# A change to a kernel

A Trainium2 kernel in raw Bass. Each change is traced through the code before it is run; then its result is given, and at the end why.

## The inputs

From the reference program:

~~~python
D_MODEL = 2048
BATCH = 1
SEQ = 256
DEPTH = 2
CHUNK = 64
N_MIXERS = 2
N_ATTN_LAYERS = (DEPTH + 1) // 2
N_GLA_LAYERS = DEPTH // 2
DIFF_HEAD_DIM = 128
DIFF_HEADS = D_MODEL // (2 * DIFF_HEAD_DIM)
Q_BLOCK = 128
GLA_HEADS = 4
GLA_KEY_DIM = D_MODEL // 2
GLA_VAL_DIM = D_MODEL
GLA_DK = GLA_KEY_DIM // GLA_HEADS
GLA_DV = GLA_VAL_DIM // GLA_HEADS
GLA_GATE_RANK = 16
GLA_GATE_TAU = 16.0
D_FF = 4 * D_MODEL
DN_ALPHA = (2.0 * DEPTH) ** 0.25
DN_BETA = (8.0 * DEPTH) ** -0.25
LN_EPS = 1e-5
RMS_EPS = 1e-6
kernel_name = "hybrid_diffattn_gla_deepnorm_encoder"
_drawn_inputs = setup_inputs
def setup_inputs(seed: int = 0) -> dict:
    key = jax.random.key(seed)
    ks = jax.random.split(key, 20)
    D = D_MODEL
    NA, NG = N_ATTN_LAYERS, N_GLA_LAYERS
    def nrm(k, shape, scale):
        return jax.random.normal(k, shape, jnp.float32) * scale
    x = nrm(ks[0], (BATCH, SEQ, D), 1.0)
    qk_cols = 4 * DIFF_HEADS * DIFF_HEAD_DIM
    v_cols = 2 * DIFF_HEADS * DIFF_HEAD_DIM
    attn_w_qkv = jnp.concatenate(
        [nrm(ks[1], (NA, D, qk_cols), D ** -0.5),
         nrm(ks[2], (NA, D, v_cols), D ** -0.5 * DN_BETA)], axis=-1)
    attn_w_o = nrm(ks[3], (NA, v_cols, D), v_cols ** -0.5 * DN_BETA)
    attn_lambda = nrm(ks[4], (NA, 4, DIFF_HEAD_DIM), 0.1)
    attn_subln = 1.0 + nrm(ks[5], (NA, 2 * DIFF_HEAD_DIM), 0.01)
    gla_w_in = jnp.concatenate(
        [nrm(ks[6], (NG, D, 2 * GLA_KEY_DIM), D ** -0.5),
         nrm(ks[7], (NG, D, GLA_VAL_DIM), D ** -0.5 * DN_BETA),
         nrm(ks[8], (NG, D, GLA_VAL_DIM), D ** -0.5),
         nrm(ks[9], (NG, D, GLA_GATE_RANK), D ** -0.5)], axis=-1)
    gla_w_gk2 = nrm(ks[10], (NG, GLA_GATE_RANK, GLA_KEY_DIM), GLA_GATE_RANK ** -0.5)
    gla_b_gk = nrm(ks[11], (NG, GLA_KEY_DIM), 0.01)
    gla_norm = 1.0 + nrm(ks[12], (NG, GLA_DV), 0.01)
    gla_w_o = nrm(ks[13], (NG, GLA_VAL_DIM, D), GLA_VAL_DIM ** -0.5 * DN_BETA)
    mlp_w1 = nrm(ks[14], (DEPTH, D, D_FF), D ** -0.5 * DN_BETA)
    mlp_w2 = nrm(ks[15], (DEPTH, D_FF, D), D_FF ** -0.5 * DN_BETA)
    ln_g = 1.0 + nrm(ks[16], (DEPTH, 2, D), 0.01)
    ln_b = nrm(ks[17], (DEPTH, 2, D), 0.01)
    return {"x": x,
            "attn_w_qkv": attn_w_qkv, "attn_w_o": attn_w_o,
            "attn_lambda": attn_lambda, "attn_subln": attn_subln,
            "gla_w_in": gla_w_in, "gla_w_gk2": gla_w_gk2, "gla_b_gk": gla_b_gk,
            "gla_norm": gla_norm, "gla_w_o": gla_w_o,
            "mlp_w1": mlp_w1, "mlp_w2": mlp_w2,
            "ln_g": ln_g, "ln_b": ln_b}
def setup_inputs(seed=0):
    import zlib
    import numpy as np
    out = dict(_drawn_inputs(seed))
    spreads = {}
    factors = {'attn_subln': 8.0, 'gla_b_gk': 8.0, 'gla_norm': 8.0, 'ln_g': 2.692, 'ln_b': 2.732}
    for name, (base, spread) in spreads.items():
        noise = np.random.default_rng([zlib.crc32(name.encode()), seed]).standard_normal(out[name].shape)
        drawn = base * np.exp(spread * noise) if base else spread * noise
        out[name] = __import__('jax').numpy.asarray(drawn.astype(out[name].dtype))
    for name, factor in factors.items():
        out[name] = (out[name] * factor).astype(out[name].dtype)
    return out
~~~

## The kernel

This version passes the check below. Parts that the changes do not touch are left out, as marked.

~~~python
import math
from contextlib import ExitStack
import concourse.bass as bass
from concourse import mybir
F32 = mybir.dt.float32
F32R = mybir.dt.float32r
ALU = mybir.AluOpType
ACT = mybir.ActivationFunctionType
AX_X = mybir.AxisListType.X
P = 128
D = 2048
SEQ = 256
TB = SEQ // P
KT = D // P
COLS = 512
TILES = 4
KPT = KT // TILES
QUARTERS = D // COLS
DEPTH = 2
FF = 4 * D
CHUNKS = FF // D
CHUNK = 64
N_CHUNKS = SEQ // CHUNK
HEADS = 8
DH = 128
PAIRS = HEADS // 2
LAM_INIT = 0.8 - 0.6 * math.exp(-0.3 * 0)
Q_SCALE = DH ** -0.5
MASKED = -3.0e38
GLA_HEADS = 4
KEY = D // 2
DK = KEY // GLA_HEADS
DKT = DK // P
DV = D // GLA_HEADS
RANK = 16
TAU = 16.0
GLA_Q_SCALE = DK ** -0.5
ALPHA = (2.0 * DEPTH) ** 0.25
LN_EPS = 1e-5
RMS_EPS = 1e-6
G_WO = 3 * PAIRS
G_MLP = [G_WO + QUARTERS, 0]
G_GLA = G_MLP[0] + 8 * CHUNKS
G_VR = G_GLA + 4
G_GWO = G_VR + 2 * GLA_HEADS
G_MLP[1] = G_GWO + QUARTERS
N_GROUPS = G_MLP[1] + 8 * CHUNKS
COLS_MLP = [2 * PAIRS, 2 * PAIRS + 4 * CHUNKS + 4]
COLS_GLA = 2 * PAIRS + 4 * CHUNKS
RES_MLP = [QUARTERS, 2 * QUARTERS + 4 * CHUNKS]
RES_GWO = QUARTERS + 4 * CHUNKS
ROWS_WO = PAIRS
ROWS_MLP = [ROWS_WO + QUARTERS, 0]
ROWS_VR = ROWS_MLP[0] + 4 * CHUNKS
ROWS_GWO = ROWS_VR + 2 * GLA_HEADS
ROWS_MLP[1] = ROWS_GWO + QUARTERS
LN_BANKS = (5, 6, 7)
def build(nc, x, attn_w_qkv, attn_w_o, attn_lambda, attn_subln, gla_w_in, gla_w_gk2, gla_b_gk,
          gla_norm, gla_w_o, mlp_w1, mlp_w2, ln_g, ln_b, out):
    ctx = ExitStack()
    with ctx:
        def sb(name, shape, dt=F32):
            return ctx.enter_context(nc.sbuf_tensor(name, shape, dt))
        def sem(name):
            return ctx.enter_context(nc.semaphore(name))
        raw = sb("raw", [P, TILES, KPT, COLS])
        hi = sb("hi", [P, TILES, KPT, COLS], F32R)
        lo = sb("lo", [P, TILES, KPT, COLS], F32R)
        X = sb("X", [P, KT, 2, SEQ], F32R)
# ... lines 70 to 73 left out
        F = nc.alloc_sbuf_tensor_at("F", [P, KT, 2, SEQ], F32R, offset=f_at)
        G = nc.alloc_sbuf_tensor_at("G", [P, GLA_HEADS, DKT, 4, SEQ], F32, offset=f_at)
        G_QD, G_KI, G_D, G_R = range(4)
# ... lines 77 to 95 left out
        def part(at, *dims):
            n = math.prod(dims)
            v = work[:, at:at + n]
            if len(dims) == 1:
                return v
            names = "abc"[:len(dims)]
            return v.rearrange(f"p ({' '.join(names)}) -> p {' '.join(names)}",
                               **{k: d for k, d in zip(names, dims)})
# ... lines 104 to 135 left out
        ps = ctx.enter_context(nc.psum_tensor("ps", [P, 8, COLS], F32))
# ... lines 137 to 145 left out
        lo_ready = sem("lo_ready")
        w_used = sem("w_used")
# ... lines 148 to 157 left out
        x_lo = sem("x_lo")
# ... lines 159 to 215 left out
        w_go = gla_w_o[0].rearrange("(t p) n -> p t n", p=P)
        w_1 = [mlp_w1[m].rearrange("(t p) n -> p t n", p=P) for m in range(DEPTH)]
        w_2 = [mlp_w2[m].rearrange("(t p) n -> p t n", p=P) for m in range(DEPTH)]
        x_rows = x[0].rearrange("(t p) n -> p t n", p=P)
        out_rows = out[0].rearrange("(t p) n -> p t n", p=P)
        def blk(t):
            return slice(t * P, (t + 1) * P)
        def place(L, i):
            return (i % TB, i // TB) if L == 0 else (i // QUARTERS, i % QUARTERS)
        def x_needed(L, j):
            return 2 * j + 2 if L == 0 else 8 * L + QUARTERS + j + 1
        block = ctx.enter_context(nc.Block())
        @block.sync
        def _(sp):
            def load_group(g, w, col, row=0):
                for j in range(TILES):
                    sp.wait_ge(lo_ready, 4 * g + j - 3)
                    sp.dma_start(raw[:, j], w[:, bass.ds(row + KPT * j, KPT), bass.ds(col, COLS)]
                                 ).then_inc(raw_full[j], 16)
            for q in range(QUARTERS):
                c = slice(q * COLS, (q + 1) * COLS)
                for t in range(TB):
                    sp.dma_start(res[:, t, c], x_rows[:, t, c]).then_inc(x_loaded[q], 16)
                sp.dma_start(raw[:, q], w_qkv[:, KPT * q:KPT * (q + 1), 0:COLS]).then_inc(raw_full[q], 16)
            load_group(1, w_qkv, D)
            with sp.Fori(0, PAIRS - 1) as c:
                load_group(3 * c + 2, w_qkv, 2 * D + COLS * c)
                load_group(3 * c + 3, w_qkv, COLS * c + COLS)
                load_group(3 * c + 4, w_qkv, COLS * c + (D + COLS))
            load_group(3 * PAIRS - 1, w_qkv, 2 * D + COLS * (PAIRS - 1))
            with sp.Fori(0, QUARTERS) as q:
                load_group(q + G_WO, w_o, COLS * q)
            def load_mlp(m):
                with sp.Fori(0, CHUNKS) as ch:
                    with sp.Fori(0, QUARTERS) as q:
                        load_group(8 * ch + q + G_MLP[m], w_1[m], D * ch + COLS * q)
                    with sp.Fori(0, QUARTERS) as q:
                        load_group(8 * ch + q + (G_MLP[m] + 4), w_2[m], COLS * q, KT * ch)
            load_mlp(0)
            with sp.Fori(0, 4) as q:
                load_group(q + G_GLA, w_in, COLS * q)
            with sp.Fori(0, GLA_HEADS) as h:
                load_group(2 * h + G_VR, w_in, COLS * h + 2 * KEY)
                load_group(2 * h + (G_VR + 1), w_in, COLS * h + (2 * KEY + D))
            with sp.Fori(0, QUARTERS) as q:
                load_group(q + G_GWO, w_go, COLS * q)
            load_mlp(1)
            for i in range(TB * QUARTERS):
                t, q = place(4, i)
                c = slice(q * COLS, (q + 1) * COLS)
                sp.wait_ge(ln_quarter, 8 * 3 + i + 1)
                sp.dma_start(out_rows[:, t, c], res[:, t, c]).then_inc(out_stored, 16)
            sp.wait_ge(out_stored, 16 * TB * QUARTERS)
        @block.gpsimd
        def _(pool):
            def load_gb(layer, i):
                for n, src in enumerate((ln_g, ln_b)):
                    pool.dma_start(ln_gb[:, n, :], src[layer, i].partition_broadcast(P)).then_inc(gb_loaded, 16)
            def scale_residual(L):
                for i in range(TB * QUARTERS):
                    t, q = place(L, i)
                    pool.wait_ge(ln_turned, 8 * L + i + 1)
                    r = res[:, t, q * COLS:(q + 1) * COLS]
                    pool.tensor_scalar(r, r, ALPHA, None, ALU.mult).then_inc(res_scaled, 1)
            def ln_powers(L):
                for t in range(TB):
                    pool.wait_ge(ln_var, 2 * (L - 1) + t + 1)
                    pool.tensor_tensor(ln_rstd[:, t, 1:2], ln_rstd[:, t, 0:1], minus_half[:, 0:1],
                                       ALU.pow).then_inc(ln_pow, 1)
            def rms_power(n, hp):
                pool.wait_ge(ms_ready, n + 1)
                pool.tensor_tensor(rms_rstd[:, hp, 1, :], rms_rstd[:, hp, 0, :], minus_half[:, :],
                                   ALU.pow).then_inc(rms_pow, 1)
            def gla_power(h):
                pool.wait_ge(gms_ready, h + 1)
                pool.tensor_tensor(rms_rstd[:, 0, 1, :], rms_rstd[:, 0, 0, :], minus_half[:, :],
                                   ALU.pow).then_inc(grms_pow, 1)
# ... lines 293 to 324 left out
            def stage_keys(h):
                if not isinstance(h, int) or h:
                    pool.wait_ge(pairs_done, h)
                pool.tensor_copy(part(0, 2048), G[:, bass.ds(h, 1)].rearrange("p h a b c -> p (h a b c)")
                                 ).then_inc(keys_staged, 1)
            def mask_pairs(h):
                pool.wait_ge(pairs_copied, h + 1)
                pool.sem_inc(pairs_seen, 1)
                d = pairT.rearrange("p (b t) -> p b t", t=P)[:, 0::2, :]
                pool.affine_select(out=d, in_=d, compare_op=ALU.is_ge, fill=0.0, base=0,
                                   pattern=[[0, 2], [1, P]], channel_multiplier=-1).then_inc(pairs_masked, 1)
            def gain_r(h):
                for t in range(TB):
                    pool.wait_ge(r_gated, 2 * h + t + 1)
                    pool.tensor_tensor(silu_r[:, t, :], silu_r[:, t, :], gla_gain, ALU.mult).then_inc(r_gained, 1)
# ... lines 340 to 359 left out
        def _(pe):
            def mm(o, w, m, start, stop):
                return pe.matmul(o, w, m, start=start, stop=stop)
            def rows_pass(g, t, acts, after=None, ready=None):
                acc = ps[:, 4 * t, :]
                for j in range(TILES):
                    if t == 0:
                        pe.wait_ge(lo_ready, 4 * g + j + 1)
                        if ready:
                            pe.wait_ge(*ready(j))
                    for k in range(KPT):
                        a = 4 * j + k
                        first, last = a == 0, a == KT - 1
                        mm(acc, acts[:, a, 0, blk(t)], hi[:, j, k, :], first, False)
                        mm(acc, acts[:, a, 0, blk(t)], lo[:, j, k, :], False, False)
                        m = mm(acc, acts[:, a, 1, blk(t)], hi[:, j, k, :], False, last)
                    if t == 1:
                        m.then_inc(w_used, 1)
                    elif j == TILES - 1:
                        m.then_inc(first_block_done, 1)
                    if after and (t, j) in after:
                        after[t, j]()
            def rows_late(g, acts, ready, bank_free, after=None):
                for t, tiles in ((0, (0, 1, 2)), (1, (0, 1, 2)), (0, (3,)), (1, (3,))):
                    for j in tiles:
                        if j == 0:
                            pe.wait_ge(*bank_free[t])
                        if t == 0:
                            pe.wait_ge(lo_ready, 4 * g + j + 1)
                            pe.wait_ge(*ready(j))
                        acc = ps[:, 4 * t, :]
                        for k in range(KPT):
# ... lines 392 to 395 left out
                        if t == 1:
                            m.then_inc(w_used, 1)
                        elif j == TILES - 1:
                            m.then_inc(first_block_done, 1)
                        if after and (t, j) in after:
                            after[t, j]()
            def cols_group(g, par, acts, after=None, ready=None):
                for j in range(TILES):
                    pe.wait_ge(lo_ready, 4 * g + j + 1)
                    if ready:
                        pe.wait_ge(*ready(j))
                    for k in range(KPT):
                        a = 4 * j + k
                        first, last = a == 0, a == KT - 1
                        for i in range(4):
                            acc = ps[:, 4 * par + i, :]
                            if first:
                                mm(acc, hi[:, j, k, blk(i)], acts[:, a, :, :], True, False)
                            m = mm(acc[:, 0:SEQ], lo[:, j, k, blk(i)], acts[:, a, 0, :], False, False)
                            if not first:
                                m = mm(acc, hi[:, j, k, blk(i)], acts[:, a, :, :], False, last)
                        if k == KPT - 1:
                            m.then_inc(w_used, 1)
                        if after and (j, k) in after:
                            after[j, k]()
            def turn_quarter(L, i):
                t, q = place(L, i)
                if L:
                    pe.wait_ge(ln_quarter, 8 * (L - 1) + i + 1)
                elif t == 0:
                    pe.wait_ge(x_loaded[q], 16 * TB)
                if i >= len(LN_BANKS):
                    pe.wait_ge(x_lo, 8 * L + i + 1 - len(LN_BANKS))
                for b in range(QUARTERS):
                    m = pe.transpose(ps[:, LN_BANKS[i % 3], blk(b)], res[:, t, blk(4 * q + b)], ident[:, :])
                m.then_inc(ln_turned, 1)
            def late_quarters(L):
                return {(0, 1): lambda: turn_quarter(L, 5), (1, 0): lambda: turn_quarter(L, 6),
                        (1, 2): lambda: turn_quarter(L, 7)}
            pe.wait_ge(consts_ready, 4)
            for i in range(4):
                turn_quarter(0, i)
            def scores(n, hp, c):
                pe.wait_ge(halves_added, 4 * c + 4)
                if hp:
                    pe.wait_ge(maxes, 4 * n)
                for s in range(2):
                    i = 2 * hp + s
                    mm(ps[:, 1 + s, 0:P], qT[:, i, blk(0)], kT[:, i, blk(0)], True, True)
                    m = mm(ps[:, 1 + s, P:P + SEQ], qT[:, i, blk(1)], kT[:, i, :], True, True)
                m.then_inc(scores_done, 1)
            def turn_mixed(n, hp):
                pe.wait_ge(mixed_ready, n + 1)
                for b in range(3):
                    m = pe.transpose(ps[:, 3 + 4 * hp, blk(b)], mixed[:, blk(b)], ident[:, :])
                m.then_inc(mixed_turned, 1)
            def weigh_values(n, hp, c):
                pe.wait_ge(mixedT_ready, n + 1)
                pe.wait_ge(v_copied, 2 * c + 2)
                o, col = ps[:, 5 + hp, :], slice(hp * SEQ, (hp + 1) * SEQ)
                mm(o[:, 0:SEQ], mixedT[:, hp, blk(0)], v_rows[:, 0, col], True, True)
                mm(o[:, SEQ:], mixedT[:, hp, blk(1)], v_rows[:, 0, col], True, False)
                mm(o[:, SEQ:], mixedT[:, hp, blk(2)], v_rows[:, 1, col], False, True).then_inc(pv_done, 1)
            def turn_output(n, hp):
                pe.wait_ge(o_normed, 2 * n + 2)
                if hp == 0:
                    pe.wait_ge(mixedT_ready, n + 2)
                bank = ps[:, 7 - 2 * hp, :]
                for e in range(2):
                    for t in range(TB):
                        m = pe.transpose(bank[:, e * SEQ + t * P:e * SEQ + (t + 1) * P],
                                         o_norm[:, hp, t, blk(e)], ident[:, :])
                m.then_inc(o_turned, 1)
            def v_group(g, c):
                pe.wait_ge(halves_added, 4 * c + 2)
                rows_pass(g, 0, X, {(0, 1): lambda: scores(2 * c, 0, c)})
                pe.wait_ge(halves_added, 4 * c + 4)
                rows_pass(g, 1, X, {(1, 0): lambda: scores(2 * c + 1, 1, c), (1, 1): lambda: turn_mixed(2 * c, 0)})
            cols_group(0, 0, X, {(0, 1): lambda: turn_quarter(0, 4), (0, 2): lambda: turn_quarter(0, 5),
                                 (1, 0): lambda: turn_quarter(0, 6), (1, 1): lambda: turn_quarter(0, 7)},
                       ready=lambda j: (x_lo, x_needed(0, j)))
            pe.wait_ge(x_lo, 8)
            cols_group(1, 1, X)
            with pe.Fori(0, PAIRS - 1) as c:
                v_group(3 * c + 2, c)
                pe.wait_ge(v_copied, 2 * c + 1)
                pe.wait_ge(maxes, 8 * c + 8)
                pe.wait_ge(mixedT_ready, 2 * c + 1)
                cols_group(3 * c + 3, 0, X, {
                    (0, 3): lambda: (weigh_values(2 * c, 0, c), turn_mixed(2 * c + 1, 1)),
# ... lines 486 to 492 left out
            rows_late(G_WO, F, lambda j: (o_lo, 2 * j + 2), ((v_copied, 2 * c + 1), (v_copied, 2 * c + 2)), {
                (0, 0): lambda: (weigh_values(2 * c, 0, c), turn_mixed(2 * c + 1, 1)),
                (0, 2): lambda: weigh_values(2 * c + 1, 1, c),
                (1, 0): lambda: turn_output(2 * c, 0), (1, 1): lambda: turn_output(2 * c + 1, 1)})
            def out_groups(g0, r0, n, acts):
                with pe.Fori(0, n) as q:
                    pe.wait_ge(res_added, 2 * q + (2 * r0 - 1))
                    rows_pass(q + g0, 0, acts)
                    pe.wait_ge(res_added, 2 * q + 2 * r0)
                    rows_pass(q + g0, 1, acts)
            def last_out_group(g, r, acts, L):
                pe.wait_ge(res_added, 2 * r - 1)
                rows_pass(g, 0, acts)
                pe.wait_ge(res_added, 2 * r)
                if L == 4:
                    rows_pass(g, 1, acts)
                    return
                rows_pass(g, 1, acts, {(1, 1): lambda: (turn_quarter(L, 0), turn_quarter(L, 1)),
                                       (1, 2): lambda: turn_quarter(L, 2), (1, 3): lambda: turn_quarter(L, 3)})
                turn_quarter(L, 4)
            out_groups(G_WO + 1, 1, QUARTERS - 2, F)
            last_out_group(G_WO + 3, 3, F, 1)
            def up_pair(m, L, g, n, r, first):
                pe.wait_ge(res_added, 2 * r - 1)
                pe.wait_ge(halves_added, 2 * n - 2)
                if first:
                    cols_group(g, 0, X, late_quarters(L), lambda j: (x_lo, x_needed(L, j)))
                    pe.wait_ge(x_lo, 8 * L + 8)
                else:
                    cols_group(g, 0, X)
                pe.wait_ge(res_added, 2 * r)
                pe.wait_ge(halves_added, 2 * n)
                cols_group(g + 1, 1, X)
            def down_first(m, ch, g, n, r):
                rows_late(g, F, lambda j: (f_lo, 8 * ch + (32 * m + 2 * j + 2)),
                          ((halves_added, 2 * n - 2), (halves_added, 2 * n)))
            def mlp(m, L):
                g0, n0, r0 = G_MLP[m], COLS_MLP[m], RES_MLP[m]
                up_pair(m, L, g0, n0, r0, True)
                up_pair(m, L, g0 + 2, n0 + 2, r0, False)
                down_first(m, 0, g0 + 4, n0 + 4, r0)
                out_groups(g0 + 5, r0 + 1, 3, F)
                with pe.Fori(1, CHUNKS - 1) as ch:
                    with pe.Fori(0, 2) as p:
                        up_pair(m, L, 8 * ch + 2 * p + g0, 4 * ch + 2 * p + n0, 4 * ch + r0, False)
                    down_first(m, ch, 8 * ch + (g0 + 4), 4 * ch + (n0 + 4), 4 * ch + r0)
                    with pe.Fori(0, 3) as q:
                        pe.wait_ge(res_added, 8 * ch + 2 * q + (2 * r0 + 1))
                        rows_pass(8 * ch + q + (g0 + 5), 0, F)
                        pe.wait_ge(res_added, 8 * ch + 2 * q + (2 * r0 + 2))
                        rows_pass(8 * ch + q + (g0 + 5), 1, F)
                ch = CHUNKS - 1
                with pe.Fori(0, 2) as p:
                    up_pair(m, L, 2 * p + (g0 + 8 * ch), 2 * p + (n0 + 4 * ch), r0 + 4 * ch, False)
                down_first(m, ch, g0 + 8 * ch + 4, n0 + 4 * ch + 4, r0 + 4 * ch)
                out_groups(g0 + 8 * ch + 5, r0 + 4 * ch + 1, 2, F)
                last_out_group(g0 + 8 * ch + 7, r0 + 4 * ch + 3, F, L + 1)
            mlp(0, 1)
            def gate_inputs():
                pe.wait_ge(x_lo, 24)
                z = ps[0:RANK, 4, :]
                for a in range(KT):
                    if a == 0:
                        mm(z, wz_hi[:, a, :], X[:, a, :, :], True, False)
                    m = mm(z[:, 0:SEQ], wz_lo[:, a, :], X[:, a, 0, :], False, False)
                    if a:
                        m = mm(z, wz_hi[:, a, :], X[:, a, :, :], False, a == KT - 1)
                m.then_inc(z_done, 1)
            def gate_scores():
                pe.wait_ge(zT_ready, 1)
                pe.wait_ge(gk2_loaded, 16)
                for i in range(KEY // P):
                    m = mm(ps[:, 4 + i // 2, (i % 2) * SEQ:(i % 2 + 1) * SEQ], w_gk2[0:RANK, blk(i)],
                           zT[0:RANK, :], True, True)
                m.then_inc(gk_done, 1)
            pe.wait_ge(res_added, 2 * RES_GWO)
            cols_group(G_GLA, 0, X, late_quarters(2) | {(2, 0): gate_inputs, (2, 3): gate_scores},
                       lambda j: (x_lo, x_needed(2, j)))
            pe.wait_ge(gk_act, 1)
            cols_group(G_GLA + 1, 1, X)
            pe.wait_ge(halves_added, 2 * COLS_GLA + 2)
            cols_group(G_GLA + 2, 0, X)
            pe.wait_ge(halves_added, 2 * COLS_GLA + 4)
            cols_group(G_GLA + 3, 1, X)
            def key_pairs(h):
                pe.wait_ge(keys_staged, h + 1)
                plan = [(0, 0, G_KI, 0), (1, 0, G_D, 0), (2, 0, G_R, 0), (2, 1, G_KI, P), (3, 0, G_R, P), (3, 1, G_D, P)]
                for chunk, sblk, kind, at in plan:
                    col = chunk * CHUNK if sblk == 0 else SEQ + (chunk - 2) * CHUNK
                    for e in range(DKT):
                        m = mm(ps[:, 1, col:col + CHUNK], keys[:, e, kind, at:at + P],
                               keys[:, e, G_QD, chunk * CHUNK:(chunk + 1) * CHUNK], e == 0, e == DKT - 1)
                m.then_inc(pairs_done, 1)
            def weigh_gla(h):
                pe.wait_ge(pairs_masked, h + 1)
                pe.wait_ge(v_copied, 2 * h + (2 * PAIRS + 2))
                mm(ps[:, 2, :], pairT[:, 0:P], gla_v[:, 0, :], True, True)
                mm(ps[:, 3, :], pairT[:, P:2 * P], gla_v[:, 0, :], True, False)
                mm(ps[:, 3, :], pairT[:, 2 * P:3 * P], gla_v[:, 1, :], False, True).then_inc(go_done, 1)
            def turn_gla(h, t):
                pe.wait_ge(go_normed, 2 * h + t + 1)
                for e in range(DV // P):
                    m = pe.transpose(ps[:, 5 + t, blk(e)], gla_o[:, t, blk(e)], ident[:, :])
                m.then_inc(go_turned, 1)
            def r_group(h):
                pe.wait_ge(v_copied, 2 * h + (2 * PAIRS + 1))
                rows_pass(2 * h + (G_VR + 1), 0, X, {(0, 0): lambda: key_pairs(h), (0, 3): lambda: weigh_gla(h)})
                pe.wait_ge(v_copied, 2 * h + (2 * PAIRS + 2))
                rows_pass(2 * h + (G_VR + 1), 1, X)
# ... lines 602 to 619 left out
        def _(act):
            def split_hi(g, j):
                act.wait_ge(raw_full[j], 16 * g + 16)
                if not isinstance(g, int) or g:
                    act.wait_ge(w_used, 4 * g + j - 3)
                act.activation(hi[:, j], raw[:, j], ACT.Copy).then_inc(hi_ready, 1)
            def split_some(g, n):
                for j in range(n):
                    split_hi(g, j)
            def split_all(g):
                split_some(g, TILES)
# ... lines 631 to 641 left out
            def x_hi_quarter(L, i):
                t, q = place(L, i)
                act.wait_ge(ln_turned, 8 * L + i + 1)
                act.activation(X[:, 4 * q:4 * q + 4, 0, blk(t)],
                               ps[:, LN_BANKS[i % 3], :].rearrange("p (b t) -> p b t", t=P),
                               ACT.Copy).then_inc(x_hi, 1)
# ... lines 648 to 655 left out
            def exps(n, hp):
                act.wait_ge(neg_max_ready, n + 1)
                for s in range(2):
                    for t, (a, b) in enumerate(((0, P), (P, 384))):
                        i = 2 * s + t
                        act.activation(probs[:, s, a:b], probs[:, s, a:b], ACT.Exp, bias=neg_max[:, i:i + 1],
                                       accum_out=row_sum[:, i:i + 1]).then_inc(exps_done, 1)
            def copy_mixedT(n, hp):
                act.wait_ge(mixed_turned, n + 1)
                act.activation(mixedT[:, hp, :], ps[:, 3 + 4 * hp, 0:384], ACT.Copy).then_inc(mixedT_ready, 1)
            def squares(n, hp):
                act.wait_ge(pv_done, n + 1)
                for t in range(TB):
                    act.activation(o_norm[:, hp, t, :], ps[:, 5 + hp, t * SEQ:(t + 1) * SEQ], ACT.Square,
                                   accum_out=sq_sum[:, hp, t:t + 1]).then_inc(sq_done, 1)
            def o_hi_head(n, hp):
                act.wait_ge(o_turned, n + 1)
                act.activation(F[:, bass.ds(2 * n, 2), 0, :],
                               ps[:, 7 - 2 * hp, :].rearrange("p (e t) -> p e t", e=2), ACT.Copy).then_inc(o_hi, 1)
            def copy_v(k, bank_done, dst):
                act.wait_ge(*bank_done)
                act.activation(dst, ps[:, 4 * k, :], ACT.Copy).then_inc(v_copied, 1)
# ... lines 678 to 714 left out
            o_hi_head(2 * c, 0)
            o_hi_head(2 * c + 1, 1)
            split_all(G_WO + 1)
            with act.Fori(0, 2) as q:
                split_all(q + (G_WO + 2))
            def ln_window(g, L):
                if L == 4:
                    return
                split_hi(g + 1, 0)
                x_hi_quarter(L, 0)
                x_hi_quarter(L, 1)
                split_hi(g + 1, 1)
                x_hi_quarter(L, 2)
                split_hi(g + 1, 2)
                x_hi_quarter(L, 3)
                split_hi(g + 1, 3)
                for i in range(QUARTERS, TB * QUARTERS):
                    x_hi_quarter(L, i)
            ln_window(G_WO + 3, 1)
            def up_window(g, n, par, k, fk):
                split_some(g + 1, 3)
                copy_halves(g, n, par, mlp_half)
                split_hi(g + 1, 3)
                for s in range(2):
                    act.wait_ge(squared, k + (s + 1))
                    act.activation(F[:, bass.ds(fk + 2 * s, 2), 0, :], mlp_hidden[:, s], ACT.Copy).then_inc(f_hi, 1)
            def mlp(m, L):
                g0, n0 = G_MLP[m], COLS_MLP[m]
                with act.Fori(0, CHUNKS - 1) as ch:
                    with act.Fori(0, 2) as p:
                        for e in range(2):
                            up_window(8 * ch + 2 * p + (g0 + e), 4 * ch + 2 * p + (n0 + e), e,
                                      8 * ch + 4 * p + (32 * m + 2 * e), 8 * p + 4 * e)
                    with act.Fori(0, 4) as q:
                        split_all(8 * ch + q + (g0 + 5))
                ch = CHUNKS - 1
                with act.Fori(0, 2) as p:
                    for e in range(2):
                        up_window(2 * p + (g0 + e + 8 * ch), 2 * p + (n0 + e + 4 * ch), e,
                                  4 * p + (32 * m + 2 * e + 8 * ch), 8 * p + 4 * e)
                with act.Fori(0, 3) as q:
                    split_all(q + (g0 + 8 * ch + 5))
                ln_window(g0 + 8 * ch + 7, L + 1)
# ... lines 758 to 770 left out
            act.wait_ge(gk_act, 2)
            act.activation(gk_tmp, gk_tmp, ACT.Exp, scale=-1.0).then_inc(gk_act, 1)
            act.wait_ge(gk_act, 3)
            act.activation(gk_tmp, gk_tmp, ACT.Ln, bias=1.0).then_inc(gk_act, 1)
            split_hi(G_GLA + 1, 3)
            act.wait_ge(scanned, 8)
            Gf = G[:, :, :, :, :].rearrange("p h e k t -> p (h e) k t")
            act.activation(Gf[:, :, G_QD, :], cum, ACT.Exp, scale=1.0 / TAU).then_inc(decays_ready, 1)
            copy_halves(G_GLA, COLS_GLA, 0, gla_half)
            act.activation(Gf[:, :, G_KI, :], cum, ACT.Exp, scale=-1.0 / TAU).then_inc(decays_ready, 1)
            act.wait_ge(to_last_ready, 1)
            act.activation(Gf[:, :, G_D, :].rearrange("p i (b c t) -> p i b c t", b=2, c=2)[:, :, :, 0, :],
                           to_last[:, :, 0::2, :], ACT.Exp, scale=1.0 / TAU).then_inc(decays_ready, 1)
            act.activation(Gf[:, :, G_R, CHUNK:P], to_last[:, :, 1, :], ACT.Exp, scale=1.0 / TAU
                           ).then_inc(decays_ready, 1)
# ... lines 786 to 792 left out
            def o_hi_gla(h, t):
                act.wait_ge(go_turned, 2 * h + t + 1)
                act.activation(F[:, bass.ds(4 * h, 4), 0, blk(t)],
                               ps[:, 5 + t, :].rearrange("p (e t) -> p e t", t=P), ACT.Copy).then_inc(go_hi, 1)
            def exp_r_block(h, t):
                act.wait_ge(*((first_block_done, 2 * h + (ROWS_VR + 2)) if t == 0
                              else (w_used, 8 * h + 4 * (G_VR + 2))))
                if t:
                    act.wait_ge(r_gated, 2 * h + t)
                act.activation(sig, ps[:, 4 * t, :], ACT.Exp, scale=-1.0).then_inc(exp_r, 1)
# ... lines 803 to 835 left out
        def _(dve):
            def split_lo(g, j):
                dve.wait_ge(hi_ready, 4 * g + j + 1)
                dve.tensor_tensor(lo[:, j], raw[:, j], hi[:, j].bitcast(F32), ALU.subtract).then_inc(lo_ready, 1)
            def split_some(g, n):
                for j in range(n):
                    split_lo(g, j)
            def split_all(g):
                split_some(g, TILES)
            def x_lo_quarter(L, i):
                t, q = place(L, i)
                dve.wait_ge(x_hi, 8 * L + i + 1)
                dve.tensor_tensor(X[:, 4 * q:4 * q + 4, 1, blk(t)],
                                  ps[:, LN_BANKS[i % 3], :].rearrange("p (b t) -> p b t", t=P),
                                  X[:, 4 * q:4 * q + 4, 0, blk(t)].bitcast(F32), ALU.subtract).then_inc(x_lo, 1)
            def add_residual(t, col, done):
                dve.wait_ge(*done)
                d = res[:, t, bass.ds(col, COLS)]
                dve.tensor_tensor(d, d, ps[:, 4 * t, :], ALU.add).then_inc(res_added, 1)
# ... lines 855 to 897 left out
            def normalise(n, hp):
                dve.wait_ge(sq_done, 2 * n + 2)
                dve.tensor_scalar(rms_rstd[:, hp, 0, :], sq_sum[:, hp, :], 1.0 / SEQ, RMS_EPS,
                                  ALU.mult, ALU.add).then_inc(ms_ready, 1)
                dve.wait_ge(rms_pow, n + 1)
                for t in range(TB):
                    dve.scalar_tensor_tensor(out=o_norm[:, hp, t, :], in0=ps[:, 5 + hp, t * SEQ:(t + 1) * SEQ],
                                             scalar=rms_rstd[:, hp, 1, t:t + 1], in1=subln,
                                             op0=ALU.mult, op1=ALU.mult).then_inc(o_normed, 1)
            def o_lo_head(n, hp):
                dve.wait_ge(o_hi, n + 1)
                dve.tensor_tensor(F[:, bass.ds(2 * n, 2), 1, :],
                                  ps[:, 7 - 2 * hp, :].rearrange("p (e t) -> p e t", e=2),
                                  F[:, bass.ds(2 * n, 2), 0, :].bitcast(F32), ALU.subtract).then_inc(o_lo, 1)
            def add_halves(n, par, dst, scale=None):
                for s in range(2):
                    dve.wait_ge(half_copied, 2 * n + (s + 1))
# ... lines 915 to 921 left out
            def v_window(g, c):
                softmax_max(2 * c, 0)
                mix_maps(2 * c, 0)
                split_lo(g + 1, 0)
                softmax_max(2 * c + 1, 1)
                split_lo(g + 1, 1)
                mix_maps(2 * c + 1, 1)
                split_lo(g + 1, 2)
                split_lo(g + 1, 3)
# ... lines 931 to 955 left out
            o_lo_head(2 * c, 0)
            o_lo_head(2 * c + 1, 1)
            def stats_of(t, q, r, static):
                dve.wait_ge(res_added, 2 * r + (t + 1))
                if static:
                    dve.bn_stats(ln_stats[:, t, q, :], res[:, t, q * COLS:(q + 1) * COLS]).then_inc(ln_dve, 1)
                else:
                    dve.bn_stats(ln_stats[:, t, bass.ds(q, 1), :].rearrange("p a b -> p (a b)"),
                                 res[:, t, bass.ds(COLS * q, COLS)]).then_inc(ln_dve, 1)
            def out_window(g, q, r, rows, with_stats, static=False):
                add_residual(0, COLS * q, (first_block_done, rows + 1))
                if with_stats:
                    stats_of(0, q, r, static)
                split_all(g + 1)
                add_residual(1, COLS * q, (w_used, 4 * g + 4))
                if with_stats:
                    stats_of(1, q, r, static)
            LN_STEPS = 2 * QUARTERS + TB * (1 + QUARTERS)
            def ln_start(L, t):
                at = ln_at(L, t)
                dve.wait_ge(ln_dve, at)
                dve.bn_aggr(ln_mean_var[:, t, :], ln_stats[:, t].rearrange("p a b -> p (a b)")).then_inc(ln_dve, 1)
                dve.wait_ge(ln_dve, at + 1)
                dve.tensor_scalar(ln_rstd[:, t, 0:1], ln_mean_var[:, t, 1:2], LN_EPS, None,
                                  ALU.add).then_inc(ln_var, 1)
                dve.wait_ge(gb_loaded, 32 * L)
            def centre(L, t, q):
                c = slice(q * COLS, (q + 1) * COLS)
                dve.scalar_tensor_tensor(out=res[:, t, c], in0=res[:, t, c], scalar=ln_mean_var[:, t, 0:1],
                                         in1=ln_gb[:, 0, c], op0=ALU.subtract, op1=ALU.mult).then_inc(ln_dve, 1)
            def scale(L, t, q):
                c = slice(q * COLS, (q + 1) * COLS)
                if q == 0:
                    dve.wait_ge(ln_pow, 2 * (L - 1) + t + 1)
                dve.wait_ge(ln_dve, ln_at(L, t) + 2 + q)
                dve.scalar_tensor_tensor(out=res[:, t, c], in0=res[:, t, c], scalar=ln_rstd[:, t, 1:2],
                                         in1=ln_gb[:, 1, c], op0=ALU.mult, op1=ALU.add).then_inc(ln_quarter, 1)
            def ln_at(L, t):
                return LN_STEPS * (L - 1) + (2 * QUARTERS - 1 + t) + t * (1 + QUARTERS)
            def ln_window(g, r, rows, L):
                q = QUARTERS - 1
                add_residual(0, COLS * q, (first_block_done, rows + 1))
                stats_of(0, q, r, True)
                ln_start(L, 0)
                for f, i in ((centre, 0), (centre, 1), (scale, 0), (centre, 2), (scale, 1), (centre, 3), (scale, 2),
                             (scale, 3)):
                    f(L, 0, i)
                if L < 4:
                    split_lo(g + 1, 0)
                    x_lo_quarter(L, 0)
                    x_lo_quarter(L, 1)
                add_residual(1, COLS * q, (w_used, 4 * g + 4))
                stats_of(1, q, r, True)
                ln_start(L, 1)
                centre(L, 1, 0)
                scale(L, 1, 0)
                if L == 4:
                    for f, i in ((centre, 1), (scale, 1), (centre, 2), (scale, 2), (centre, 3), (scale, 3)):
                        f(L, 1, i)
                    return
                for i in (2, 3, 4):
                    x_lo_quarter(L, i)
                centre(L, 1, 1)
                scale(L, 1, 1)
                split_lo(g + 1, 1)
                x_lo_quarter(L, 5)
                centre(L, 1, 2)
                scale(L, 1, 2)
                centre(L, 1, 3)
                scale(L, 1, 3)
                split_lo(g + 1, 2)
                x_lo_quarter(L, 6)
                x_lo_quarter(L, 7)
                split_lo(g + 1, 3)
            dve.wait_ge(res_scaled, 8)
            out_window(G_WO, 0, 0, ROWS_WO, True, True)
            with dve.Fori(1, QUARTERS - 1) as q:
                out_window(q + G_WO, q, q, q + ROWS_WO, True)
            ln_window(G_WO + 3, 3, ROWS_WO + 3, 1)
            def up_window(g, n, par, k, fk):
                split_some(g + 1, 3)
                dve.wait_ge(lo_ready, 4 * g + 7)
                for s in range(2):
                    dve.wait_ge(half_copied, 2 * n + (s + 1))
                    b = 4 * par + 2 * s
                    dve.tensor_tensor(mlp_hidden[:, s], ps[:, b:b + 2, 0:SEQ], mlp_half[:, s], ALU.add
                                      ).then_inc(halves_added, 1)
                for s in range(2):
                    dve.wait_ge(halves_added, 2 * n + (s + 1))
                    dve.scalar_tensor_tensor(out=mlp_hidden[:, s], in0=mlp_hidden[:, s], scalar=0.0,
                                             in1=mlp_hidden[:, s], op0=ALU.max, op1=ALU.mult).then_inc(squared, 1)
                split_lo(g + 1, 3)
                for s in range(2):
                    dve.wait_ge(f_hi, k + (s + 1))
                    dve.tensor_tensor(F[:, bass.ds(fk + 2 * s, 2), 1, :], mlp_hidden[:, s],
                                      F[:, bass.ds(fk + 2 * s, 2), 0, :].bitcast(F32), ALU.subtract
                                      ).then_inc(f_lo, 1)
            def mlp(m, L):
                g0, n0, r0, w0 = G_MLP[m], COLS_MLP[m], RES_MLP[m], ROWS_MLP[m]
                with dve.Fori(0, CHUNKS - 1) as ch:
                    with dve.Fori(0, 2) as p:
                        for e in range(2):
                            up_window(8 * ch + 2 * p + (g0 + e), 4 * ch + 2 * p + (n0 + e), e,
                                      8 * ch + 4 * p + (32 * m + 2 * e), 8 * p + 4 * e)
                    dve.wait_ge(res_scaled, 8 * (L + 1))
                    with dve.Fori(0, 4) as q:
                        out_window(8 * ch + q + (g0 + 4), q, 4 * ch + q + r0, 4 * ch + q + w0, False)
                ch = CHUNKS - 1
                with dve.Fori(0, 2) as p:
                    for e in range(2):
                        up_window(2 * p + (g0 + e + 8 * ch), 2 * p + (n0 + e + 4 * ch), e,
                                  4 * p + (32 * m + 2 * e + 8 * ch), 8 * p + 4 * e)
                with dve.Fori(0, 3) as q:
                    out_window(q + (g0 + 8 * ch + 4), q, q + (r0 + 4 * ch), q + (w0 + 4 * ch), True)
                ln_window(g0 + 8 * ch + 7, r0 + 4 * ch + 3, w0 + 4 * ch + 3, L + 1)
            mlp(0, 1)
            split_lo(G_GLA + 1, 0)
            split_lo(G_GLA + 1, 1)
            dve.wait_ge(z_half_copied, 1)
            dve.tensor_tensor(zT[0:RANK, :], ps[0:RANK, 4, 0:SEQ], z_half[0:RANK, :], ALU.add).then_inc(zT_ready, 1)
            split_lo(G_GLA + 1, 2)
            dve.wait_ge(gk_act, 4)
# ... lines 1078 to 1104 left out
            def gla_k(u):
# ... lines 1106 to 1115 left out
                for s in range(2):
# ... lines 1117 to 1132 left out
                    for e in range(DKT):
                        dve.tensor_scalar(r[:, e, 0:CHUNK], G[:, h, e, G_D, 0:CHUNK],
                                          chunk_decay[:, 2 * h + e, 0:1], None, ALU.mult).then_inc(key_step, 1)
                    dve.wait_ge(key_step, step + 6)
                    for e in range(DKT):
                        dve.tensor_scalar(r[:, e, P:2 * P], r[:, e, 0:P],
                                          chunk_decay[:, 2 * h + e, 1:2], None, ALU.mult).then_inc(key_step, 1)
            gla_q(0)
            split_some(G_GLA + 2, 3)
# ... lines 1142 to 1150 left out
            def gate_r_block(h, t):
                dve.wait_ge(exp_r, 2 * h + (t + 1))
                dve.tensor_scalar(sig, sig, 1.0, None, ALU.add).then_inc(sig_step, 1)
                dve.wait_ge(sig_step, 4 * h + (2 * t + 1))
                dve.reciprocal(sig, sig).then_inc(sig_step, 1)
                dve.wait_ge(sig_step, 4 * h + (2 * t + 2))
                dve.tensor_tensor(silu_r[:, t, :], ps[:, 4 * t, :], sig, ALU.mult).then_inc(r_gated, 1)
# ... lines 1158 to 1171 left out
            def o_lo_gla(h, t):
                dve.wait_ge(go_hi, 2 * h + (t + 1))
                dve.tensor_tensor(F[:, bass.ds(4 * h, 4), 1, blk(t)],
                                  ps[:, 5 + t, :].rearrange("p (e t) -> p e t", t=P),
                                  F[:, bass.ds(4 * h, 4), 0, blk(t)].bitcast(F32), ALU.subtract).then_inc(go_lo, 1)
            with dve.Fori(0, GLA_HEADS - 1) as h:
                r_window(h)
                o_lo_gla(h, 0)
                o_lo_gla(h, 1)
                split_all(2 * h + (G_VR + 3))
            h = GLA_HEADS - 1
            r_window(h)
            o_lo_gla(h, 0)
            o_lo_gla(h, 1)
            dve.wait_ge(res_scaled, 24)
            out_window(G_GWO, 0, RES_GWO, ROWS_GWO, True, True)
            with dve.Fori(1, QUARTERS - 1) as q:
                out_window(q + G_GWO, q, q + RES_GWO, q + ROWS_GWO, True)
            ln_window(G_GWO + 3, RES_GWO + 3, ROWS_GWO + 3, 3)
            mlp(1, 3)
_INS = ["x", "attn_w_qkv", "attn_w_o", "attn_lambda", "attn_subln", "gla_w_in", "gla_w_gk2", "gla_b_gk",
        "gla_norm", "gla_w_o", "mlp_w1", "mlp_w2", "ln_g", "ln_b"]
_OUTS = [((1, SEQ, D), "float32")]
def kernel(**inputs):
    import numpy as _np
# ... lines 1197 to 1201 left out
    for name in _INS:
        a = _np.ascontiguousarray(inputs[name])
        arrays[f"in_{name}_dram"] = a
        args.append(nc.dram_tensor(f"in_{name}_dram", a.shape, _mybir.dt.from_np(a.dtype), kind="ExternalInput").ap())
    for i, (shape, dtype) in enumerate(_OUTS):
        dt = _mybir.dt.from_np(_np.dtype(dtype))
        args.append(nc.dram_tensor(f"out_{i}_dram", shape, dt, kind="ExternalOutput").ap())
# ... lines 1209 to 1213 left out
~~~

## The check

Each version is built for the chip and then run in the instruction-level simulator with its race detector on. The run must end, and the outputs must be finite and agree with the reference within bounds. A version can fail by a data race, a semaphore race, a deadlock, NaN or inf, wrong values, a read of memory that it has not written, or a refusal by the build. The simulator fills memory that was never written with NaN and refuses most reads of bytes that still belong to an earlier tile.

## Change 1, to the kernel above

~~~diff
--- before.py
+++ after.py
@@ -222,8 +222,6 @@
             return slice(t * P, (t + 1) * P)
         def place(L, i):
             return (i % TB, i // TB) if L == 0 else (i // QUARTERS, i % QUARTERS)
-        def x_needed(L, j):
-            return 2 * j + 2 if L == 0 else 8 * L + QUARTERS + j + 1
         block = ctx.enter_context(nc.Block())
         @block.sync
         def _(sp):
@@ -429,9 +427,31 @@
                 for b in range(QUARTERS):
                     m = pe.transpose(ps[:, LN_BANKS[i % 3], blk(b)], res[:, t, blk(4 * q + b)], ident[:, :])
                 m.then_inc(ln_turned, 1)
-            def late_quarters(L):
-                return {(0, 1): lambda: turn_quarter(L, 5), (1, 0): lambda: turn_quarter(L, 6),
-                        (1, 2): lambda: turn_quarter(L, 7)}
+            def cols_by_block(g, L, after=None):
+                turn = {(1, 0): 4, (2, 0): 5, (2, 2): 6, (3, 0): 7}
+                for t in range(TB):
+                    for j in range(TILES):
+                        if t == 0:
+                            pe.wait_ge(lo_ready, 4 * g + j + 1)
+                        pe.wait_ge(x_lo, 8 * L + QUARTERS * t + j + 1)
+                        for k in range(KPT):
+                            a = 4 * j + k
+                            first, last = a == 0, a == KT - 1
+                            for i in range(4):
+                                acc = ps[:, i, :].rearrange("p (s t) -> p s t", s=2)
+                                if first:
+                                    mm(acc[:, :, blk(t)], hi[:, j, k, blk(i)], acts_of(a, t), True, False)
+                                m = mm(acc[:, 0, blk(t)], lo[:, j, k, blk(i)], X[:, a, 0, blk(t)], False, False)
+                                if not first:
+                                    m = mm(acc[:, :, blk(t)], hi[:, j, k, blk(i)], acts_of(a, t), False, last)
+                            if t == 1 and k == KPT - 1:
+                                m.then_inc(w_used, 1)
+                            if t == 0 and (j, k) in turn:
+                                turn_quarter(L, turn[j, k])
+                            if after and (t, j, k) in after:
+                                after[t, j, k]()
+            def acts_of(a, t):
+                return X[:, a, :, blk(t)]
             pe.wait_ge(consts_ready, 4)
             for i in range(4):
                 turn_quarter(0, i)
@@ -473,7 +493,7 @@
                 rows_pass(g, 1, X, {(1, 0): lambda: scores(2 * c + 1, 1, c), (1, 1): lambda: turn_mixed(2 * c, 0)})
             cols_group(0, 0, X, {(0, 1): lambda: turn_quarter(0, 4), (0, 2): lambda: turn_quarter(0, 5),
                                  (1, 0): lambda: turn_quarter(0, 6), (1, 1): lambda: turn_quarter(0, 7)},
-                       ready=lambda j: (x_lo, x_needed(0, j)))
+                       ready=lambda j: (x_lo, 2 * j + 2))
             pe.wait_ge(x_lo, 8)
             cols_group(1, 1, X)
             with pe.Fori(0, PAIRS - 1) as c:
@@ -509,14 +529,13 @@
                     return
                 rows_pass(g, 1, acts, {(1, 1): lambda: (turn_quarter(L, 0), turn_quarter(L, 1)),
                                        (1, 2): lambda: turn_quarter(L, 2), (1, 3): lambda: turn_quarter(L, 3)})
-                turn_quarter(L, 4)
             out_groups(G_WO + 1, 1, QUARTERS - 2, F)
             last_out_group(G_WO + 3, 3, F, 1)
             def up_pair(m, L, g, n, r, first):
                 pe.wait_ge(res_added, 2 * r - 1)
                 pe.wait_ge(halves_added, 2 * n - 2)
                 if first:
-                    cols_group(g, 0, X, late_quarters(L), lambda j: (x_lo, x_needed(L, j)))
+                    cols_by_block(g, L)
                     pe.wait_ge(x_lo, 8 * L + 8)
                 else:
                     cols_group(g, 0, X)
@@ -566,8 +585,7 @@
                            zT[0:RANK, :], True, True)
                 m.then_inc(gk_done, 1)
             pe.wait_ge(res_added, 2 * RES_GWO)
-            cols_group(G_GLA, 0, X, late_quarters(2) | {(2, 0): gate_inputs, (2, 3): gate_scores},
-                       lambda j: (x_lo, x_needed(2, j)))
+            cols_by_block(G_GLA, 2, {(1, 2, 3): gate_inputs, (1, 3, 1): gate_scores})
             pe.wait_ge(gk_act, 1)
             cols_group(G_GLA + 1, 1, X)
             pe.wait_ge(halves_added, 2 * COLS_GLA + 2)
@@ -721,13 +739,13 @@
                 if L == 4:
                     return
                 split_hi(g + 1, 0)
+                split_hi(g + 1, 1)
                 x_hi_quarter(L, 0)
                 x_hi_quarter(L, 1)
-                split_hi(g + 1, 1)
+                split_hi(g + 1, 2)
                 x_hi_quarter(L, 2)
-                split_hi(g + 1, 2)
+                split_hi(g + 1, 3)
                 x_hi_quarter(L, 3)
-                split_hi(g + 1, 3)
                 for i in range(QUARTERS, TB * QUARTERS):
                     x_hi_quarter(L, i)
             ln_window(G_WO + 3, 1)
@@ -962,11 +980,16 @@
                 else:
                     dve.bn_stats(ln_stats[:, t, bass.ds(q, 1), :].rearrange("p a b -> p (a b)"),
                                  res[:, t, bass.ds(COLS * q, COLS)]).then_inc(ln_dve, 1)
-            def out_window(g, q, r, rows, with_stats, static=False):
+            def out_window(g, q, r, rows, with_stats, static=False, late=False):
+                if late:
+                    split_some(g + 1, 3)
                 add_residual(0, COLS * q, (first_block_done, rows + 1))
                 if with_stats:
                     stats_of(0, q, r, static)
-                split_all(g + 1)
+                if late:
+                    split_lo(g + 1, 3)
+                else:
+                    split_all(g + 1)
                 add_residual(1, COLS * q, (w_used, 4 * g + 4))
                 if with_stats:
                     stats_of(1, q, r, static)
@@ -1004,31 +1027,33 @@
                     split_lo(g + 1, 0)
                     x_lo_quarter(L, 0)
                     x_lo_quarter(L, 1)
+                    split_lo(g + 1, 1)
                 add_residual(1, COLS * q, (w_used, 4 * g + 4))
                 stats_of(1, q, r, True)
                 ln_start(L, 1)
+                if L == 4:
+                    for i in range(QUARTERS):
+                        centre(L, 1, i)
+                        scale(L, 1, i)
+                    return
+                x_lo_quarter(L, 2)
+                split_lo(g + 1, 2)
+                x_lo_quarter(L, 3)
                 centre(L, 1, 0)
                 scale(L, 1, 0)
-                if L == 4:
-                    for f, i in ((centre, 1), (scale, 1), (centre, 2), (scale, 2), (centre, 3), (scale, 3)):
-                        f(L, 1, i)
-                    return
-                for i in (2, 3, 4):
-                    x_lo_quarter(L, i)
+                split_lo(g + 1, 3)
                 centre(L, 1, 1)
                 scale(L, 1, 1)
-                split_lo(g + 1, 1)
-                x_lo_quarter(L, 5)
+                x_lo_quarter(L, 4)
                 centre(L, 1, 2)
                 scale(L, 1, 2)
+                x_lo_quarter(L, 5)
                 centre(L, 1, 3)
                 scale(L, 1, 3)
-                split_lo(g + 1, 2)
                 x_lo_quarter(L, 6)
                 x_lo_quarter(L, 7)
-                split_lo(g + 1, 3)
             dve.wait_ge(res_scaled, 8)
-            out_window(G_WO, 0, 0, ROWS_WO, True, True)
+            out_window(G_WO, 0, 0, ROWS_WO, True, True, True)
             with dve.Fori(1, QUARTERS - 1) as q:
                 out_window(q + G_WO, q, q, q + ROWS_WO, True)
             ln_window(G_WO + 3, 3, ROWS_WO + 3, 1)
@@ -1058,14 +1083,16 @@
                             up_window(8 * ch + 2 * p + (g0 + e), 4 * ch + 2 * p + (n0 + e), e,
                                       8 * ch + 4 * p + (32 * m + 2 * e), 8 * p + 4 * e)
                     dve.wait_ge(res_scaled, 8 * (L + 1))
-                    with dve.Fori(0, 4) as q:
+                    out_window(8 * ch + (g0 + 4), 0, 4 * ch + r0, 4 * ch + w0, False, True, True)
+                    with dve.Fori(1, 3) as q:
                         out_window(8 * ch + q + (g0 + 4), q, 4 * ch + q + r0, 4 * ch + q + w0, False)
                 ch = CHUNKS - 1
                 with dve.Fori(0, 2) as p:
                     for e in range(2):
                         up_window(2 * p + (g0 + e + 8 * ch), 2 * p + (n0 + e + 4 * ch), e,
                                   4 * p + (32 * m + 2 * e + 8 * ch), 8 * p + 4 * e)
-                with dve.Fori(0, 3) as q:
+                out_window(g0 + 8 * ch + 4, 0, r0 + 4 * ch, w0 + 4 * ch, True, True, True)
+                with dve.Fori(1, 2) as q:
                     out_window(q + (g0 + 8 * ch + 4), q, q + (r0 + 4 * ch), q + (w0 + 4 * ch), True)
                 ln_window(g0 + 8 * ch + 7, r0 + 4 * ch + 3, w0 + 4 * ch + 3, L + 1)
             mlp(0, 1)
@@ -1184,7 +1211,7 @@
             o_lo_gla(h, 0)
             o_lo_gla(h, 1)
             dve.wait_ge(res_scaled, 24)
-            out_window(G_GWO, 0, RES_GWO, ROWS_GWO, True, True)
+            out_window(G_GWO, 0, RES_GWO, ROWS_GWO, True, True, True)
             with dve.Fori(1, QUARTERS - 1) as q:
                 out_window(q + G_GWO, q, q + RES_GWO, q + ROWS_GWO, True)
             ln_window(G_GWO + 3, RES_GWO + 3, ROWS_GWO + 3, 3)
~~~

### Trace

**Step 1. The hunks in order.**
- H1 removes `x_needed`.
- H2 replaces `late_quarters` by `cols_by_block(g, L, after)` and `acts_of`. They use PSUM banks 0 to 3 in token halves, read `hi`, `lo` and `X`, wait on `lo_ready` and `x_lo`, increment `w_used`, and turn quarters 4 to 7 in banks 5 to 7.
- H3 inlines `2 * j + 2` for layer 0.
- H4 drops `turn_quarter(L, 4)` from `last_out_group`; `up_pair` now calls `cols_by_block(g, L)`.
- H5 does the same for `G_GLA`, with `gate_inputs` at (1,2,3) and `gate_scores` at (1,3,1).
- H6 reorders `split_hi` against `x_hi_quarter` in ACT's `ln_window`.
- H7 adds `late` to `out_window`: three splits before the first `add_residual`.
- H8 reorders DVE's `ln_window`.
- H9 uses `late` in `G_WO`.
- H10 peels q=0 out of the two DVE loops in `mlp`: `Fori(0, 4)` becomes one call plus `Fori(1, 3)`, and `Fori(0, 3)` becomes one call plus `Fori(1, 2)`.
- H11 uses `late` in `G_GWO`.

**Step 2. H1 and H3: is a removed name still used?** The two other uses, in `up_pair` and the `G_GLA` call, go away in H4 and H5. At L=0 the inlined value equals the old one.

**Step 3. H2: do the two accumulation groups in one bank spoil each other?** For t=0 the start matmul writes `acc[:, :, blk(0)]`, which is columns 0–127 and 256–383 of bank i. The Trainium skill's PSUM page states that `first_mm` clears the bits of the whole 2 KiB bank but not the data. The t=0 group reaches a=15 in all four banks before t=1 issues its start, so its sums are complete and need no bits afterwards. Within t=1, the start sets bits on both halves of `blk(1)`, and the `lo` matmul adds onto the s=0 half. The shapes agree: the destination is [P, 2, 128] and `X[:, a, :, blk(t)]` is the same. The numbers hold.

**Step 4. H2: are the operands ready?** The quarter (t, j) has index 4t+j under `place` for L>0, and the wait is `x_lo >= 8 * L + QUARTERS * t + j + 1`. `x_lo_quarter` itself follows `x_hi`, so both planes of rows 4j to 4j+3 are written. While t=0 is read, ACT and DVE write only `blk(1)`. All four `lo_ready` values are met in t=0 and remain met in t=1. `w_used` rises once per tile in t=1, four per group as before, after the last read of the tile.

**Step 5. H2, H4, H6, H8: can the turns lock up?** Take group g' = g+1.
- In `last_out_group`, (1,1) increments `w_used` to 4g+2 and then turns quarters 0 and 1. ACT needs 4g+1 and 4g+2 for its two splits before `x_hi_quarter(L, 0)`; both are present.
- Turn 3 needs `x_lo` 8L+1. DVE produces it before `add_residual(1, …)`, which needs `w_used` 4g+4, incremented ahead of turn 3.
- Turn 4 sits at (1,0) of t=0. It needs `ln_quarter` 8(L-1)+5 from `scale(L, 1, 0)`, which DVE reaches after `x_lo_quarter(L, 3)`; that needs turn 3 only.
- `x_lo_quarter(L, 4)` needs turn 4 only. Turn 5 needs `scale(L, 1, 1)`, which comes before it.
- Turn 6 needs `scale(L, 1, 2)`, after quarter 4. Turn 7 needs `scale(L, 1, 3)`, after quarter 5.

Each need comes earlier in its producer's queue, so no cycle forms here. Reuse of banks 5 to 7 is guarded by `x_lo, 8 * L + i + 1 - len(LN_BANKS)`.

**Step 6. H5: do the gates still get their producers?** `gate_inputs` waits for `x_lo` 24. `gate_scores` writes banks 4 to 7 after that point and waits for `zT_ready`. DVE reaches `zT` after `split_lo(G_GLA + 1, 0)` and `(…, 1)`, whose `w_used` increments come at t=1, j=0 and j=1. The ACT lines between are left out; the `w_used` count at `gate_scores` includes j=2, as it did before.

**Step 7. H7, H9, H11: does splitting first block `add_residual(0)`?** `split_lo(g + 1, j)` for j below 3 needs `w_used` 4g+j+1. In `rows_late`, the tiles (0, 1, 2) of both blocks run before (0, 3), so those increments do not depend on this window's residual add. For `G_GWO` the PE lines are left out.

**Step 8. H10: what does `Fori(1, 3)` cover?** The meaning of the second argument follows from the passing code. DVE runs `out_window(G_WO, 0, …)`, then `dve.Fori(1, QUARTERS - 1)`, then `ln_window` for q=3. QUARTERS is 4, so the loop must be q = 1, 2: an exclusive stop. A trip count would give q=3 twice. PE agrees: chunk 0, `pe.Fori(1, CHUNKS - 1)`, then chunk 3 gives 1, 2.

So the new `Fori(1, 3)` runs q = 1 and 2. The old `Fori(0, 4)` ran 0, 1, 2, 3. Window q=3 of each of the first three chunks is gone. Likewise `Fori(1, 2)` runs q=1 only, losing q=2 of the last chunk.

**Step 9. Following the lost window, MLP 0, chunk 0.** Here g0 = G_MLP[0] = 12+4 = 16 and r0 = 4. DVE handles g = 20, 21, 22, so its splits reach group 23 and `lo_ready` reaches 96. `res_added` is 8 from `w_o` plus 6, which is 14.
- PE's group 23 is q=2 of `out_groups(g0 + 5, r0 + 1, 3, F)`. It needs `res_added` 13 and 14; both arrive, and `w_used` reaches 96.
- PE then enters chunk 1. `up_pair` has r = 8 and waits for `res_added` 2·8−1 = 15. Only 14 exist.
- ACT splits group 24, so `hi_ready` becomes 100. It then needs `split_hi(25, 0)`: `w_used` 97 and `raw_full[0]` 416.
- The sync queue's load of group 25 tile 0 waits for `lo_ready` 4·25−3 = 97. Only 96 exist.
- DVE goes to `up_window` with g = 24, whose first act is `split_lo(25, 0)`, waiting for `hi_ready` 101. Only 100 exist.

Nobody else increments `res_added`, `lo_ready`, `hi_ready` or `w_used` in the printed lines. DVE waits on ACT; ACT waits on PE and the load; both of these wait on DVE.

**Step 10. Weighing.** The block-wise group, turn order and bank use close on their waits. The peeled loops do not: one window per chunk is dropped, and the counts stop on every schedule, before any output is stored. No race or wrong value was found ahead of it. The forecast is a hang in MLP 0 at the passage from chunk 0 to chunk 1.

Verdict before the run: it deadlocks (chance of passing: 3 in 100).

### Result

The version deadlocked.

~~~text
DeadlockException: Deadlock detected!
simulate(): machine quiescent with 16 timeline(s) still parked — deadlock:
  core 0 I-10007: parked on SemWait { wait: SyncWait { sync_type: semaphore, id: 114, ant_name: Some("hi_ready"), wait_mode: sem_ge_reg, wait_value: None, wait_reg: Some("DVE_tmp_10004") }, receive_overhead_ns: 7 }
  core 0 I-11524: parked on SemWait { wait: SyncWait { sync_type: semaphore, id: 115, ant_name: Some("lo_ready"), wait_mode: sem_ge_reg, wait_value: None, wait_reg: Some("SP_tmp_254") }, receive_overhead_ns: 0 }
  core 0 I-11580: parked on SemWait { wait: SyncWait { sync_type: semaphore, id: 120, ant_name: Some("res_added"), wait_mode: sem_ge_reg, wait_value: None, wait_reg: Some("PE_tmp_3075") }, receive_overhead_ns: 12 }
  core 0 I-11626: parked on SemWait { wait: SyncWait { sync_type: semaphore, id: 104, ant_name: Some("raw_full0"), wait_mode: sem_ge_reg, wait_value: None, wait_reg: Some("Activation_tmp_8447") }, receive_overhead_ns: 4 }
  core 0 I-737: parked on SemWait { wait: SyncWait { sync_type: semaphore, id: 122, ant_name: Some("ln_var"), wait_mode: sem_ge_imm, wait_value: Some(3), wait_reg: None }, receive_overhead_ns: 35 }
[cut]
~~~

## Trying a fix

Steps 8 and 9 found it: `Fori(1, 3)` and `Fori(1, 2)` stop one window early. DVE parks on `hi_ready`, SP on `lo_ready`, PE on `res_added`, ACT on `raw_full0`; Pool's `ln_var` 3 is the L=2 norm. The message is cut. Both exclusive stops need one more.

~~~diff
--- before.py
+++ after.py
@@ -1085,5 +1085,5 @@
                     dve.wait_ge(res_scaled, 8 * (L + 1))
                     out_window(8 * ch + (g0 + 4), 0, 4 * ch + r0, 4 * ch + w0, False, True, True)
-                    with dve.Fori(1, 3) as q:
+                    with dve.Fori(1, 4) as q:
                         out_window(8 * ch + q + (g0 + 4), q, 4 * ch + q + r0, 4 * ch + q + w0, False)
                 ch = CHUNKS - 1
@@ -1093,5 +1093,5 @@
                                   4 * p + (32 * m + 2 * e + 8 * ch), 8 * p + 4 * e)
                 out_window(g0 + 8 * ch + 4, 0, r0 + 4 * ch, w0 + 4 * ch, True, True, True)
-                with dve.Fori(1, 2) as q:
+                with dve.Fori(1, 3) as q:
                     out_window(q + (g0 + 8 * ch + 4), q, q + (r0 + 4 * ch), q + (w0 + 4 * ch), True)
                 ln_window(g0 + 8 * ch + 7, r0 + 4 * ch + 3, w0 + 4 * ch + 3, L + 1)
~~~

The peeled call plus q = 1, 2, 3 gives the four windows of each earlier chunk; the last chunk gets q = 0, 1, 2 before `ln_window`. `res_added`, `lo_ready` and `ln_dve` then reach their former totals. Pool's wait for `ln_var` 3 shows that the L=1 turns had worked. The remaining risk is a fault not yet reached: the gates in `G_GLA` and the late window of `G_GWO` rest on left-out lines, though their printed waits close. Chance of passing: 88 in 100.

The patched version passed the check.

The pass confirms both stops: each earlier chunk again gets four windows, the last one three and `ln_window`. It cures the fault and gives up nothing of the change; the patched version was not run on a chip. No printed line shows another place to mend.

## Why change 1 failed

The deciding rule comes from the code: the stop of `Fori` is exclusive, since `dve.Fori(1, QUARTERS - 1)` must give q = 1, 2 to fit between window 0 and `ln_window`. Before the change, `Fori(0, 4)` and `Fori(0, 3)` covered every window. A chip would hang too: the waits are unsatisfiable, which the Trainium skill's page "Debugging Trainium Hangs" lists as a cause of hangs.

The trace in hindsight. The forecast was right. Steps 8 and 9 decided it and hold: the loop stop was read off neighbouring code, and the counts recount correctly. One sentence of step 4 goes too far: while the t=0 pass reads an early tile, ACT and DVE may still write `blk(0)` of later rows, since quarter 3 is turned just before `cols_by_block` starts and `x_lo_quarter(L, 2)` and `x_lo_quarter(L, 3)` follow `add_residual(1, …)`. The wait on `x_lo` before each tile covers those rows, so the step's conclusion stands. Steps 6 and 7 touched left-out ACT lines and the left-out PE lines around `G_GWO`, and the verdict did not rest on them. The patched version keeps `cols_by_block`, the new turn order and the `late` windows, so under this check the doubts of steps 3 to 7 are settled for the simulator. The trace named the second dropped window, q=2 of the last chunk, without following it; the patched version restores it as well.

To carry over. When the first trip of a counted loop is peeled off, check that the stop stays unchanged if it is exclusive, and total the semaphore increments that the remaining trips give against the next wait on each other engine.
